# A change to a kernel

A Trainium2 kernel in Tile. Each change is traced through the code before it is run; then its result is given, and at the end why.

## The inputs

From the reference program:

~~~python
D_MODEL = 2048
BATCH = 1
SEQ = 256
DEPTH = 1
MEM_LEN = 256
EPS = 1e-6
POOL_WINDOWS = (2, 4, 8, 16)
POOL_GROUP_DIM = D_MODEL // 8
POOL_DIM = POOL_GROUP_DIM * len(POOL_WINDOWS)
HGRN_DK = 128
HGRN_DV = 128
HGRN_HEADS = D_MODEL // 256
HGRN_DIM = HGRN_HEADS * HGRN_DK
MIX_DIM = POOL_DIM + HGRN_DIM
IN_DIM = POOL_DIM + 4 * HGRN_DIM
CHUNK = 64
XATTN_HEADS = 4
XATTN_HEAD_DIM = D_MODEL // XATTN_HEADS
N_GROUPS = 4
EXPERTS_PER_GROUP = 4
N_EXPERTS = N_GROUPS * EXPERTS_PER_GROUP
TOP_K_INNER = 2
D_EXPERT = D_MODEL // 4
kernel_name = "hybrid_pool_hgrn2_memxattn_hmoe"
_drawn_inputs = setup_inputs
def setup_inputs(seed: int = 0) -> dict:
    key = jax.random.key(seed)
    ks = jax.random.split(key, 24)
    f32 = jnp.float32
    def nrm(k, shape, scale):
        return jax.random.normal(k, shape, f32) * scale
    def gain(k, shape):
        return 1.0 + 0.02 * jax.random.normal(k, shape, f32)
    return {
        "x": nrm(ks[0], (BATCH, SEQ, D_MODEL), 1.0),
        "mem": nrm(ks[1], (BATCH, MEM_LEN, D_MODEL), 1.0),
        "norm_mix": gain(ks[2], (DEPTH, D_MODEL)),
        "w_in": nrm(ks[3], (DEPTH, D_MODEL, IN_DIM), D_MODEL ** -0.5),
        "pool_w": nrm(ks[4], (DEPTH, len(POOL_WINDOWS), POOL_GROUP_DIM, POOL_GROUP_DIM), POOL_GROUP_DIM ** -0.5),
        "pool_scale": gain(ks[5], (DEPTH, POOL_DIM)),
        "hgrn_lb_logits": nrm(ks[6], (DEPTH + 1, HGRN_DIM), 0.5),
        "hgrn_norm": gain(ks[7], (DEPTH, HGRN_DV)),
        "w_out": nrm(ks[8], (DEPTH, MIX_DIM, D_MODEL), MIX_DIM ** -0.5),
        "norm_xattn": gain(ks[9], (DEPTH, D_MODEL)),
        "norm_mem": gain(ks[10], (DEPTH, D_MODEL)),
        "xattn_wq": nrm(ks[11], (DEPTH, D_MODEL, D_MODEL), D_MODEL ** -0.5),
        "xattn_wk": nrm(ks[12], (DEPTH, D_MODEL, D_MODEL), D_MODEL ** -0.5),
        "xattn_wv": nrm(ks[13], (DEPTH, D_MODEL, D_MODEL), D_MODEL ** -0.5),
        "xattn_wo": nrm(ks[14], (DEPTH, D_MODEL, D_MODEL), D_MODEL ** -0.5),
        "norm_ffn": gain(ks[15], (DEPTH, D_MODEL)),
        "router_group": nrm(ks[16], (DEPTH, D_MODEL, N_GROUPS), D_MODEL ** -0.5),
        "router_expert": nrm(ks[17], (DEPTH, D_MODEL, N_EXPERTS), D_MODEL ** -0.5),
        "w_gate": nrm(ks[18], (DEPTH, N_EXPERTS, D_MODEL, D_EXPERT), D_MODEL ** -0.5),
        "w_up": nrm(ks[19], (DEPTH, N_EXPERTS, D_MODEL, D_EXPERT), D_MODEL ** -0.5),
        "w_down": nrm(ks[20], (DEPTH, N_EXPERTS, D_EXPERT, D_MODEL), D_EXPERT ** -0.5),
        "norm_final": gain(ks[21], (D_MODEL,)),
    }
def setup_inputs(seed=0):
    import zlib
    import numpy as np
    out = dict(_drawn_inputs(seed))
    spreads = {}
    factors = {'norm_mix': 2.831,
     'pool_scale': 3.425,
     'hgrn_norm': 3.231,
     'norm_xattn': 4.833,
     'norm_mem': 8.0,
     'norm_ffn': 3.733,
     'norm_final': 2.759}
    for name, (base, spread) in spreads.items():
        noise = np.random.default_rng([zlib.crc32(name.encode()), seed]).standard_normal(out[name].shape)
        drawn = base * np.exp(spread * noise) if base else spread * noise
        out[name] = __import__('jax').numpy.asarray(drawn.astype(out[name].dtype))
    for name, factor in factors.items():
        out[name] = (out[name] * factor).astype(out[name].dtype)
    return out
~~~

## The kernel

This version passes the check below. Parts that the changes do not touch are left out, as marked.

~~~python
import math
from contextlib import ExitStack
import concourse.bass as bass
import concourse.tile as tile
from concourse import mybir
from concourse._compat import with_exitstack
F32 = mybir.dt.float32
F32R = mybir.dt.float32r
I32 = mybir.dt.int32
I8 = mybir.dt.int8
AF = mybir.ActivationFunctionType
OP = mybir.AluOpType
AX = mybir.AxisListType
PSUM = bass.MemoryType.PSUM
D, T, KT, HEADS, DF, NE = 2048, 256, 16, 8, 512, 16
EPS = 1e-6
WINDOWS = (2, 4, 8, 16)
LEVELS = (2, 4, 8, 16, 32, 64, 128)
CAP = 64
WARM = 6
R1, R1B, R2, RAW = 5, 1, 2, 6
SLOTS = R1 + R1B + 1 + R2 + 1
TWO63 = float(2.0 ** 63)
TINY = float(2.0 ** -60)
LAST = (slice(0, 256), slice(256, 384), slice(384, 512))
C_ID, C_ONES, C_IOTA, C_TRI, C_LOW, C_SEL, C_LEV = 0, 128, 256, 320, 448, 464, 484
C_END = C_LEV + 64 * len(LEVELS)
V_MIX, V_XA, V_MEM, V_FFN, V_FIN, V_PS, V_LB0, V_LB1, V_HN, V_END = 0, 16, 32, 48, 64, 80, 88, 96, 104, 105
@with_exitstack
def tile_layer(ctx, tc, a, out, dbg=None):
    nc = tc.nc
    V, S, G, PE, SY = nc.vector, nc.scalar, nc.gpsimd, nc.tensor, nc.sync
    mm = PE.matmul
    def f(ap):
        return ap.bitcast(F32)
    consts = ctx.enter_context(tc.tile_pool(name="consts", bufs=1))
    stat = ctx.enter_context(tc.tile_pool(name="stat", bufs=1))
    raw = ctx.enter_context(tc.tile_pool(name="raw", bufs=4))
    raws = [0]
    dense = ctx.enter_context(ExitStack())
    wp = dense.enter_context(tc.tile_pool(name="wp", bufs=3))
    act2 = dense.enter_context(tc.tile_pool(name="act2", bufs=8))
    dst = dense.enter_context(tc.tile_pool(name="dst", bufs=1))
    half1 = dense.enter_context(ExitStack())
    act1 = half1.enter_context(tc.tile_pool(name="act1", bufs=8))
    attv = dense.enter_context(ExitStack())
    kvv = attv.enter_context(tc.tile_pool(name="kvv", bufs=4))
    wx = attv.enter_context(tc.tile_pool(name="wx", bufs=2))
    kvk = attv.enter_context(tc.tile_pool(name="kvk", bufs=4))
    actB = attv.enter_context(tc.tile_pool(name="actB", bufs=KT))
    pmm = dense.enter_context(tc.tile_pool(name="pmm", bufs=4, space=PSUM))
    psm = dense.enter_context(tc.tile_pool(name="psm", bufs=4, space=PSUM))
    ctx.enter_context(tc.manual_schedule(engines={mybir.EngineType.SP, mybir.EngineType.PE}))
    now, due = [0], []
    def at(d, fn):
        due.append((now[0] + d, len(due), fn))
    def step():
        now[0] += 1
        while True:
            ready = sorted((x for x in due if x[0] <= now[0]), key=lambda x: x[:2])
            if not ready:
                return
            i = due.index(ready[0])
            due[i] = (math.inf,) + due[i][1:]
            ready[0][2]()
    def flush():
        while any(x[0] < math.inf for x in due):
            step()
    pieces, state = [], {"dma": 0, "split": 0}
    rawt, hil = {}, {}
    def add_pieces(ap, order=None):
        i = len(pieces)
        for n in order or range(ap.shape[0]):
            pieces.append(ap[n])
        return i
    def raw_tile():
        n = raws[0] % RAW
        raws[0] += 1
        if n < 4:
            return raw.tile([128, 1024], F32, name="raw")
        return raw.tile([128, 1024], F32, name="rx", bufs=2)
    def load_raw(ap):
        t = raw_tile()
        SY.dma_start(t, ap)
        return t
    def load(n):
        while state["dma"] <= min(n, len(pieces) - 1):
            i = state["dma"]
            rawt[i] = load_raw(pieces[i])
            state["dma"] += 1
    def split_ap(pool, src):
        hi = pool.tile([128, 1024], F32R, name="wh")
        lo = pool.tile([128, 1024], F32R, name="wl")
        S.activation(hi, src, AF.Copy)
        state["ins"] = V.tensor_tensor(lo, src, f(hi), op=OP.subtract).ins
        return hi, lo
    AHEAD = 2
    def weights(i):
        while state["split"] <= min(i + AHEAD, len(pieces) - 1):
            s = state["split"]
            load(s + RAW - 2)
            hil[s] = split_ap(wp, rawt.pop(s))
            state["split"] += 1
        return hil.pop(i)
    def act_tile(pool):
        return pool.tile([128, 2, T], F32R, name="act")
    def actA(kt):
        return act1 if kt < 8 else act2
    def act_scaled(dst, src, col):
        S.activation(dst[:, 0], src, AF.Copy, scale=col)
        V.scalar_tensor_tensor(dst[:, 1], src, col, f(dst[:, 0]), op0=OP.mult, op1=OP.subtract)
    def act_plain(dst, src):
        S.activation(dst[:, 0], src, AF.Copy)
        V.tensor_tensor(dst[:, 1], src, f(dst[:, 0]), op=OP.subtract)
    def mm_tile(w=512):
        return pmm.tile([128, 512], F32, name="mm")[:, :w]
    def sm_tile(w=T):
        return psm.tile([128, 512], F32, name="sm")[:, :w]
    def half_t(ps, i, xs, h, first, last):
        step()
        hi, lo = weights(i)
        for k in range(8):
            sl = slice(128 * k, 128 * k + 128)
            x = xs[8 * h + k]
            mm(ps, hi[:, sl], x.rearrange("p a t -> p (a t)"), start=first and k == 0, stop=False)
        for k in range(8):
            mm(ps[:, :T], lo[:, 128 * k:128 * k + 128], xs[8 * h + k][:, 0], start=False, stop=last and k == 7)
    def joined(dst, ps):
        V.tensor_reduce(dst, ps.rearrange("p (a t) -> p t a", a=2), AX.X, OP.add)
    def proj_t(i0, xs):
        ps = mm_tile()
        for h in range(2):
            half_t(ps, i0 + h, xs, h, h == 0, h == 1)
        return ps
    def proj_n(i0, xs):
        ps = [mm_tile() for _ in range(2)]
# ... lines 137 to 149 left out
    def inv_rms(dst, ps, n):
        S.activation(dst, ps, AF.Ln, bias=eps, scale=1.0 / n)
        S.activation(dst, dst, AF.Exp, scale=-0.5)
    def rms_bcast(dst, sq):
        ps = sm_tile()
        mm(ps, ones, sq, start=True, stop=True)
        inv_rms(dst, ps, D)
    def rms_cols(dst, *sqs):
        ps = sm_tile(2)
        for t in range(2):
            for i, sq in enumerate(sqs):
                mm(ps[:, t:t + 1], sq[:, 128 * t:128 * t + 128], ones[:, :1], start=i == 0,
                   stop=i == len(sqs) - 1)
        inv_rms(dst, ps, D)
    def add_sq(sq, src, kt):
        t = sq if kt == 0 else dst.tile([128, T], F32, name="sqt", bufs=2)
        G.tensor_tensor(t, src, src, op=OP.mult)
        if kt:
            G.tensor_tensor(sq, sq, t, op=OP.add)
    def out_order(n_first):
        o = [(j, 1) for j in range(n_first)] + [(j, 0) for j in range(n_first)]
        return o + [(j, h) for j in range(n_first, KT) for h in (0, 1)]
# ... lines 172 to 181 left out
    vec = consts.tile([128, V_END], F32, name="vec")
# ... lines 183 to 185 left out
    tok = firsts.enter_context(tc.tile_pool(name="tok", bufs=4))
    zero = firsts.enter_context(tc.tile_pool(name="zero", bufs=1)).tile([128, T], F32, name="zero")
    G.memset(zero, 0.0)
    idle = sm_tile()
    for i in range(WARM):
        mm(idle, zero[:, :128], zero, start=True, stop=True)
    def load_tokens(ap):
        t = tok.tile([128, 1024], F32, name="tok")
        SY.dma_start(t, ap)
        return t
    load(0)
    mt = [load_tokens(a["memT"][0])]
    mt.append(load_tokens(a["memT"][1]))
    load(1)
    mt += [load_tokens(a["memT"][c]) for c in (2, 3)]
    load(3)
    lbv = consts.tile([128, 16], F32, name="lbv")
    SY.dma_start(lbv, a["vec"][:, V_LB0:V_LB0 + 16])
    cst = consts.tile([128, C_TRI], F32, name="cst")
    SY.dma_start(cst, a["cst"][:, :C_TRI])
    ident, ones = cst[:, C_ID:C_ID + 128], cst[:, C_ONES:C_ONES + 128]
    iota = cst[:, C_IOTA:C_IOTA + 64]
    eps = consts.tile([128, 1], F32, name="eps")
    V.memset(eps, EPS)
    def normed(pool, load_c, gain, sq):
        xs, held = [], {}
        def src(kt):
            c, k = divmod(kt, 4)
            if k == 0 and c not in held:
                held[c] = load_c(c)
            return held[c][:, 256 * k:256 * k + 256]
        def job(kt):
            x = act_tile(pool(kt))
            act_scaled(x, src(kt), vec[:, gain + kt:gain + kt + 1])
            xs.append(x)
        return (xs, [lambda kt=kt: job(kt) for kt in range(KT)],
                [lambda kt=kt: add_sq(sq, src(kt), kt) for kt in range(KT)])
    def stats(name):
        return (dst.tile([128, T], F32, name=name + "b"), dst.tile([128, 2], F32, name=name + "c"))
    sqm = dst.tile([128, T], F32, name="sqx")
    rmb, rmc = stats("rm")
    m1, jobs, squares = normed(lambda kt: actB, lambda c: mt[c], V_MEM, sqm)
    hil[0] = [wp.tile([128, 1024], F32R, name=n) for n in ("wh", "wl")]
    S.activation(hil[0][0], rawt[0], AF.Copy)
    for j in jobs[:8]:
        j()
    V.tensor_tensor(hil[0][1], rawt.pop(0), f(hil[0][0]), op=OP.subtract)
    state["split"] = 1
    head = [mm_tile() for _ in range(2)]
    half_t(head[0], i_k, m1, 0, True, False)
    for j in jobs[8:]:
        j()
    half_t(head[1], i_k + 1, m1, 0, True, False)
    mark = stat.tile([128, 1], F32, name="mark")
    first = f(hil[3][1])[:, :1]
    late = G.tensor_tensor(mark, first, first, op=OP.mult)
    def behind(j):
        with tc.issue_after(late.ins):
            j()
    for kt, j in enumerate(squares):
        at(2 + kt // 2, lambda j=j: behind(j))
    at(18, lambda: (rms_bcast(rmb, sqm), rms_cols(rmc, sqm)))
    half_t(head[0], i_k + 2, m1, 1, False, True)
    half_t(head[1], i_k + 3, m1, 1, False, True)
    sqx = dst.tile([128, T], F32, name="sqx")
    r1b = dst.tile([128, T], F32, name="r1b")
    h1, xt = [], {}
    def square(kt):
        c, k = divmod(kt, 4)
        if k == 0:
            xt[c] = load_tokens(a["xP"][c])
        add_sq(sqx, xt[c][:, 256 * k:256 * k + 256], kt)
    def normal(kt):
        c, k = divmod(kt, 4)
        x = act_tile(actA(kt))
        n = dst.tile([128, T], F32, name="sqt", bufs=2)
        V.scalar_tensor_tensor(n, xt[c][:, 256 * k:256 * k + 256], vec[:, V_MIX + kt:V_MIX + kt + 1], r1b,
                               op0=OP.mult, op1=OP.mult)
        S.activation(x[:, 0], n, AF.Copy)
        V.tensor_tensor(x[:, 1], n, f(x[:, 0]), op=OP.subtract)
        h1.append(x)
    for kt in range(KT):
        at(14 + kt, lambda kt=kt: square(kt))
    at(33, lambda: rms_bcast(r1b, sqx))
    kts = [None] * 4
    for j in range(KT):
        if j % 4 == 0:
            kts[j // 4] = kvk.tile([128, 1024], F32, name="kk")
        ps = head[j] if j < 2 else proj_t(i_k + 2 * j, m1)
# ... lines 275 to 279 left out
    for b in range(4):
        v = kvv.tile([128, 1024], F32, name="vv")
        ps = proj_n(i_vv + 8 * b, m1)
        for t in range(2):
            S.activation(v[:, 512 * t:512 * t + 512], ps[t], AF.Copy, scale=rmc[:, t:t + 1])
        vts.append(v)
    firsts.close()
    lbt = consts.tile([128, 5, 8], F32, name="lbt")
# ... lines 288 to 302 left out
    hv = mixers.enter_context(tc.tile_pool(name="hv", bufs=1, side="right"))
    v_nat = hv.tile([128, 2, 1024], F32, name="v_nat")
    hg = mixers.enter_context(tc.tile_pool(name="hg", bufs=1))
    lev = hg.tile([128, len(LEVELS) * 64], I8, name="lev")
    lev_raw = raw_tile()[:, :len(LEVELS) * 64]
    SY.dma_start(lev_raw, a["cst"][:, C_LEV:])
    V.tensor_copy(lev, lev_raw)
    for b in range(2):
        ps = proj_n(i_v + 8 * b, h1)
        for t in range(2):
            S.activation(v_nat[:, t, 512 * b:512 * b + 512], ps[t], AF.Copy)
    def sigmoid(dst, src):
        S.activation(dst, src, AF.Exp, scale=-1.0)
        V.tensor_scalar(dst, dst, TWO63, 1.0, op0=OP.min, op1=OP.add)
        S.activation(dst, dst, AF.Ln)
        S.activation(dst, dst, AF.Exp, scale=-1.0)
    def one(name, bufs):
        return hg.tile([128, T], F32, name=name, bufs=bufs)
    def hgrn_head(h):
        base = i_h + 6 * h
        kq = hg.tile([128, 2, T], F32, name="kq", bufs=2)
        ps = proj_t(base, h1)
# ... lines 325 to 332 left out
        for t in range(2):
            ts = slice(128 * t, 128 * t + 128)
            V.tensor_tensor_scan(ca[:, ts], ones, sg[:, ts], 0.0, OP.mult, OP.add)
        ps = proj_t(base + 2, h1)
        x = one("pre", 3)
# ... lines 338 to 343 left out
        ps = proj_t(base + 4, h1)
# ... lines 345 to 347 left out
        sigmoid(sg, x)
        V.scalar_tensor_tensor(gate, sg, vec[:, V_HN:V_HN + 1], x, op0=OP.mult, op1=OP.mult)
    def hgrn_mix(h, kq, ca, gate):
        sc = hg.tile([128, 3, 128], F32, name="sc", bufs=2)
        diag = sc[:, 0:3:2]
        def two(ap):
            return ap.rearrange("p (t n) -> p t n", t=2)
        def self_score():
            ps = sm_tile()
            for t in range(2):
                ts = slice(128 * t, 128 * t + 128)
                mm(ps[:, ts], kq[:, 0, ts], kq[:, 1, ts], start=True, stop=True)
            V.tensor_tensor(diag, two(ps), ident[:, None, :].to_broadcast([128, 2, 128]), op=OP.mult)
        xls = {}
        def scaled(li):
            e, xl = one("e", 4), one("xl", 6)
            xls[li] = xl
            if li == len(LEVELS):
                V.tensor_tensor(e[:, :128], ca[:, 127:128].to_broadcast([128, 128]), ca[:, :128], op=OP.subtract)
                S.activation(e[:, :128], e[:, :128], AF.Exp)
# ... lines 368 to 371 left out
            B = LEVELS[li]
            nb, hb = T // B, B // 2
            av, ev, xv = (t.rearrange("p (n b) -> p n b", b=B) for t in (ca, e, xl))
            V.tensor_tensor(ev, av, av[:, :, hb - 1:hb].to_broadcast([128, nb, B]), op=OP.subtract)
            S.activation(ev[:, :, :hb], ev[:, :, :hb], AF.Exp, scale=-1.0)
            S.activation(ev[:, :, hb:], ev[:, :, hb:], AF.Exp)
            for s in range(2):
# ... lines 379 to 381 left out
        def late(ap, B):
            if len(ap.shape) == 3:
                return ap.rearrange("p t (n b) -> p t n b", b=B)[:, :, :, B // 2:]
            return ap.rearrange("p (n b) -> p n b", b=B)[:, :, B // 2:]
        def score4(li):
            four = sm_tile(512)
            pss = [(i, four[:, 128 * (i - li):128 * (i - li) + 128]) for i in range(li, li + 4)]
            for i, ps in pss:
                xl = xls.pop(i)
                if i == len(LEVELS):
                    mm(ps, xl[:, :128], xl[:, 128:], start=True, stop=True)
                    continue
                B = LEVELS[i]
                for t in range(2):
                    ts = slice(128 * t, 128 * t + 128)
                    mm(ps[:, 64 * t:64 * t + 64].rearrange("p (n b) -> p n b", b=B // 2), xl[:, ts], late(xl[:, ts], B),
                       start=True, stop=True)
            for i, ps in pss:
                if i == len(LEVELS):
                    S.activation(sc[:, 1], ps, AF.Copy)
                    continue
                h2 = LEVELS[i] // 2
# ... lines 404 to 407 left out
        def value():
            vs = slice(128 * h, 128 * h + 128)
            po = sm_tile()
            mm(po, v_nat[:, 0, vs], sc[:, 0:2].rearrange("p a b -> p (a b)"), start=True, stop=False)
            mm(po[:, 128:], v_nat[:, 1, vs], sc[:, 2], start=False, stop=True)
            sq = one("post", 3)
            S.activation(sq, po, AF.Square)
            hold.update(po=po, sq=sq)
        def norm():
            pr = sm_tile()
            mm(pr, ones, hold["sq"], start=True, stop=True)
            r = one("post", 3)
            inv_rms(r, pr, 128)
            G.tensor_tensor(r, r, gate, op=OP.mult)
            o = one("post", 3)
            V.tensor_tensor(o, hold["po"], r, op=OP.mult)
            m = act_tile(actB)
            act_plain(m, o)
            mix[8 + h] = m
        at(5, self_score)
        for li in range(len(LEVELS) + 1):
            at(1 + li // 2, lambda li=li: scaled(li))
            if li % 4 == 0:
# ... lines 431 to 436 left out
    def pool_load(b):
        bands[b] = split_ap(wx, load_raw(a["pool"][2 * b]))[0].rearrange("p (w t n) -> p w t n", w=2, t=2)
    def pool_load2(b):
        pws[b] = split_ap(wx, load_raw(a["pool"][2 * b + 1]))
    pls = {}
    def pool_mean(g):
# ... lines 443 to 446 left out
        for c in range(2):
# ... lines 448 to 454 left out
            ph = hg.tile([128, T], F32R, name="xl", bufs=6)
            pw = hg.tile([128, T], F32R, name="e", bufs=4)
            S.activation(ph, pf, AF.Copy)
            V.tensor_tensor(pw, pf, f(ph), op=OP.subtract)
            pls[g].append((ph, pw))
    def pool_map(g):
        b, w = divmod(g, 2)
        hi, lo = pws[b]
        for d in range(2):
# ... lines 464 to 472 left out
            j = 2 * g + d
            act_scaled(m, ps, vec[:, V_PS + j:V_PS + j + 1])
            mix[j] = m
    def means(b):
        pool_mean(2 * b)
        pool_mean(2 * b + 1)
    def maps(b):
        pool_map(2 * b)
        pool_map(2 * b + 1)
# ... lines 482 to 484 left out
        ps = proj_n(i_u + 8 * b, h1)
# ... lines 486 to 498 left out
    def added(j, ps):
        for o in (0, T):
            V.tensor_tensor(xT[:, j], xT[:, j], ps[:, o:o + T], op=OP.add)
    sq2 = dst.tile([128, T], F32, name="sqx")
    h2 = []
    op, finish = {}, []
    for n, (j, h) in enumerate(o_order):
# ... lines 506 to 509 left out
        if n == 4:
            assert not any(x[0] < math.inf for x in due)
            mixers.close()
            keep = ctx.enter_context(tc.tile_pool(name="keep", bufs=1, side="right"))
            xT = keep.tile([128, KT, T], F32, name="xT")
            for c in range(4):
                SY.dma_start(xT[:, 4 * c:4 * c + 4].rearrange("p k t -> p (k t)"), a["xP"][c])
        if not first:
            finish.append(j)
        while xT is not None and finish:
            jj = finish.pop(0)
            ps = op[jj]
            added(jj, ps)
            x = act_tile(actA(jj))
            act_scaled(x, xT[:, jj], vec[:, V_XA + jj:V_XA + jj + 1])
            h2.append(x)
            add_sq(sq2, xT[:, jj], jj)
    atts = attv.enter_context(ExitStack())
    att = atts.enter_context(tc.tile_pool(name="attn", bufs=1))
    r2c = dst.tile([128, 2], F32, name="r2c")
    def q_scale():
        rms_cols(r2c, sq2)
        V.tensor_scalar(r2c, r2c, 512.0 ** -0.5, None, op0=OP.mult)
    at(4, q_scale)
    sm = [att.tile([128, 4, T], F32, name=f"sm{t}") for t in range(2)]
    red = att.tile([128, 2, 4, 4], F32, name="red")
    ksp, vsp, pTs, qts = {}, {}, {}, {}
    def k_split(h):
        ksp[h] = split_ap(wx, kts[h])
    def v_split(h):
        vsp[h] = split_ap(wx, vts[h])
    def scores(h):
        hi, lo = ksp[h]
        for t in range(2):
# ... lines 544 to 555 left out
            V.tensor_scalar(c[0], c[0], r2c[:, t:t + 1], -1.0, op0=OP.mult, op1=OP.mult)
            S.activation(s, s, AF.Exp, bias=c[0], scale=r2c[:, t:t + 1], accum_out=c[1])
            V.reciprocal(c[2], c[1])
            V.tensor_scalar(s, s, c[2], None, op0=OP.mult)
    def turn(h):
        pT = psm.tile([128, 2, T], F32, name="sm")
        for t in range(2):
            for m in range(2):
                PE.transpose(pT[:, m, 128 * t:128 * t + 128], sm[t][:, h, 128 * m:128 * m + 128], ident)
        p = att.tile([128, 2, 2, T], F32R, name="pT", bufs=2)
        S.activation(p[:, 0], pT, AF.Copy)
        V.tensor_tensor(p[:, 1], pT, f(p[:, 0]), op=OP.subtract)
        pTs[h] = p
    o2 = []
    def values(h):
        p = pTs[h]
        hi, lo = vsp[h]
        for j in range(4):
# ... lines 574 to 580 left out
            act_plain(x, ps)
            o2.append(x)
    k_split(0)
    for h in range(4):
        qts[h] = []
        for j in range(4):
            ps = proj_t(i_q + 2 * (4 * h + j), h2)
            q = act_tile(actB)
            qf = dst.tile([128, T], F32, name="sqt", bufs=2)
            joined(qf, ps)
            act_plain(q, qf)
            qts[h].append(q)
        if h < 3:
            at(2, lambda h=h: scores(h))
# ... lines 595 to 599 left out
    values(0)
    v_split(1)
    scores(3)
    v_split(2)
    values(1)
    at(1, lambda: v_split(3))
    at(2, lambda: turn(2))
    at(3, lambda: (values(2), turn(3)))
    at(4, lambda: values(3))
    order = []
    for g in range(NE // 4):
        for q in range(4):
            order += [a[n][p, q] for p in (2 * g, 2 * g + 1) for n in ("w_gate", "w_up")]
        order += [a["w_down"][p, c] for p in (2 * g, 2 * g + 1) for c in range(4)]
    rings, parts, units, taken = {}, [0], [], [0]
    slots = [0]
    def slot():
        n = slots[0] % SLOTS
        slots[0] += 1
        if n == R1 + R1B:
            return [raw.tile([128, 1024], F32, name="raw") for _ in range(4)], None
        if n == SLOTS - 1:
            t = keep.tile([128, KT, T], F32, name="xT").rearrange("p k t -> p (k t)")
        else:
            r = "ring1" if n < R1 else "ring1b" if n < R1 + R1B else "ring2"
            t = rings[r].tile([128, 4096], F32, name="wpiece")
        return [t[:, 1024 * i:1024 * i + 1024] for i in range(4)], t
    def fetch(n, halves=False):
        while parts[0] < min(n, 2 * len(order)):
            i, h = divmod(parts[0], 2)
            parts[0] += 1
            if h == 0:
                units.append(slot())
            quarters, whole = units[i]
            if i == len(order) - 1:
                if h == 1:
                    for c in LAST:
                        SY.dma_start(whole[:, 8 * c.start:8 * c.stop], a["w_last"][:, 8 * c.start:8 * c.stop])
            elif whole is None:
                for j in (2 * h, 2 * h + 1):
                    SY.dma_start(quarters[j].rearrange("p (k n) -> p k n", n=512),
                                 order[i][:, h, 2 * (j % 2):2 * (j % 2) + 2])
            elif halves:
                SY.dma_start(whole[:, 2048 * h:2048 * h + 2048].rearrange("p (k n) -> p k n", n=512), order[i][:, h])
            elif h == 0:
                SY.dma_start(whole.rearrange("p (s k n) -> p s k n", s=2, n=512), order[i])
    def unit():
        i = taken[0]
        taken[0] += 1
        fetch(2 * i + 2)
        quarters = units[i][0]
        if i == len(order) - 1:
            whole = units[i][1]
            return lambda s, k, c: whole[:, 8 * c.start:8 * c.stop].rearrange("p (i n) -> p i n", i=8)[:, 4 * s + k]
        return lambda s, k: quarters[2 * s + k // 2][:, 512 * (k % 2):512 * (k % 2) + 512]
    sq3 = dst.tile([128, T], F32, name="sqx")
    def group_logits(g):
        for c in range(4):
            mm(pl4[32 * c:32 * c + 32], rtg[:, 4 * g + c], xT[:, 4 * g + c], start=g == 0, stop=g == 2)
    def fold_logits():
        S.activation(l4, pl4, AF.Copy)
        for t in range(2):
            mm(pl[:, t], l4[:, 128 * t:128 * t + 128], sel, start=t == 0, stop=False, skip_group_check=True)
    def logits(j):
        for t in range(2):
            mm(pl[:, t], xT[:, j, 128 * t:128 * t + 128], rtg[:, j, :20], start=False, stop=j == KT - 1,
               skip_group_check=True)
    def to_rows(j, pt=None):
        pt = sm_tile() if pt is None else pt
        for t in range(2):
            ts = slice(128 * t, 128 * t + 128)
            PE.transpose(pt[:, ts], xT[:, j, ts], ident)
        S.activation(hn[:, :, 128 * j:128 * j + 128], pt.rearrange("p (t n) -> p t n", t=2), AF.Copy)
    opened = None
    for n, (j, h) in enumerate(wo_order):
        ps = mm_tile()
        half_t(ps, i_wo + n, o2, h, True, True)
        added(j, ps)
        if opened is None and len(o2) == KT:
            attv.close()
            hnp = ctx.enter_context(tc.tile_pool(name="hnp", bufs=1, side="right"))
            hn = hnp.tile([128, 2, D], F32, name="hn")
            rt = ctx.enter_context(tc.tile_pool(name="route", bufs=1, side="right"))
            rings["ring1"] = ctx.enter_context(tc.tile_pool(name="ring1", bufs=R1, side="right", reuse_waits="tile"))
            dr = ctx.enter_context(tc.tile_pool(name="dr", bufs=1, space=bass.MemoryType.DRAM))
            xs = dr.tile([128, KT, T], F32, name="xs")
            opened = n
        if n == KT - 1:
            half1.close()
            rings["ring1b"] = ctx.enter_context(tc.tile_pool(name="ring1b", bufs=R1B, side="right", reuse_waits="tile"))
        if n == KT + 1:
            rtd = dense.enter_context(tc.tile_pool(name="rtd", bufs=1))
            rtr = rtd.tile([128, KT, 20], F32, name="rtr")
            SY.dma_start(rtr.rearrange("p k n -> p (k n)"), a["rt"])
            rtg = rtd.tile([128, KT, 32], F32, name="rtg")
            G.memset(rtg, 0.0)
            V.tensor_tensor(rtg[:, :, :20], rtr, vec[:, V_FFN:V_FFN + KT, None].to_broadcast([128, KT, 20]),
                            op=OP.mult)
            trior = dst.tile([128, 256], F32R, name="rmb")
            cst2 = rtd.tile([128, C_LEV - C_TRI], F32, name="cst2")
            SY.dma_start(cst2, a["cst"][:, C_TRI:C_LEV])
            low, sel = cst2[:, 128:144], cst2[:, 144:164]
            S.activation(trior[:, :128], ones, AF.Copy)
            S.activation(trior[:, 128:], cst2[:, :128], AF.Copy)
            l4 = dst.tile([128, T], F32, name="r1b")
            pl4 = sm_tile()
            pl = sm_tile(40).rearrange("p (t n) -> p t n", t=2)
        if h == 1:
            if j % 2 and j < KT - 1:
                at(2, lambda j=j: SY.dma_start(xs[:, j - 1:j + 1], xT[:, j - 1:j + 1]))
            if j < KT - 1:
# ... lines 711 to 718 left out
            else:
                sql = dst.tile([128, T], F32, name="sqt", bufs=2)
                S.activation(sql, xT[:, j], AF.Square)
        if opened is not None:
            early = min(1 + 3 * (n - opened + 1) // 7, 2 * R1 if n <= KT else 2 * (R1 + R1B))
            fetch(early if n < 2 * KT - 3 else 2 * (R1 + R1B) + 2, halves=True)
    flush()
    logits(KT - 1)
    r3c = stat.tile([128, 2], F32, name="r3c")
# ... lines 728 to 732 left out
    sets = rt.tile([128, 10, 4], F32, name="sets")
    V.tensor_copy(sets, pl.rearrange("p t (s e) -> p (t s) e", e=4))
    gt, eq = (rtd.tile([128, 10, 4, 4], F32, name=n) for n in ("gt", "eq"))
# ... lines 736 to 740 left out
    place = rt.tile([128, 2, 5, 4], F32, name="place")
    V.tensor_reduce(place.rearrange("p t s e -> p (t s) e"), gt, AX.X, OP.add)
    ohg = rt.tile([128, 2, 4], F32, name="ohg")
    V.tensor_scalar(ohg, place[:, :, 0], 0.0, None, op0=OP.is_equal)
    pe = place[:, :, 1:5]
    def each(ap):
        return ap[:, :, :, None].to_broadcast([128, 2, 4, 4])
    mask = rtd.tile([128, 2, 4, 4], F32R, name="mask")
# ... lines 749 to 751 left out
    pk = sm_tile(32)
    mm(pk, tri_r, masks, start=True, stop=False, skip_group_check=True)
    mm(pk[:, 16:], ones_r, masks[:, :16], start=False, stop=True, skip_group_check=True)
    pos = rt.tile([128, 2, NE], F32, name="pos")
    placed = V.scalar_tensor_tensor(pos.rearrange("p t e -> p (t e)"), pk, 1.0, f(masks), op0=OP.add, op1=OP.mult)
    pn = sm_tile(16)
    mm(pn, ones_r, masks[:, :16], start=True, stop=False)
    mm(pn, ones_r, masks[:, 16:], start=False, stop=True)
    for j in range(8, KT):
        to_rows(j)
    most, mosti = rt.tile([128, 1], F32, name="most"), rt.tile([128, 1], I32, name="mosti")
# ... lines 763 to 766 left out
    def rows_split(q, i):
        t = raw.tile([128, 2, 2, 256], F32R, name="rx", bufs=2)
        o = 512 * q + 256 * i
        src = hn[:, :, o:o + 256]
        S.activation(t[:, 0], src, AF.Copy)
        V.tensor_tensor(t[:, 1], src, f(t[:, 0]), op=OP.subtract)
        return t
    with tc.high_priority(), tc.issue_after(masked.ins):
        firsts2 = [rows_split(0, i) for i in range(2)]
    def weights_of():
        scratch, used = ew.tile([128, 512], F32, name="yl"), [0]
        def small(n):
            used[0] += n
            return scratch[:, used[0] - n:used[0]]
# ... lines 781 to 790 left out
        for t in range(2):
            r = r3c[:, t:t + 1]
            S.activation(eg[:, t], val[:, 5 * t], AF.Exp, scale=r, accum_out=pg[:, t:t + 1])
            S.activation(c2[:, t], two[:, t, 1:], AF.Exp, scale=r)
        V.tensor_scalar(c1, c2, 1.0, None, op0=OP.add)
        V.tensor_tensor(c1, c1, pg[:, :, None].to_broadcast([128, 2, 4]), op=OP.mult)
# ... lines 797 to 799 left out
        comb, more = rt.tile([128, 2, NE], F32, name="comb"), small(32).rearrange("p (t g e) -> p t g e", t=2, g=4)
# ... lines 801 to 803 left out
        V.tensor_tensor(c4, c4, more, op=OP.add)
        return comb
    rings["ring2"] = ctx.enter_context(tc.tile_pool(name="ring2", bufs=R2, reuse_waits="tile"))
    ew = ctx.enter_context(tc.tile_pool(name="ew", bufs=1, reuse_waits="tile"))
    pgu = ctx.enter_context(tc.tile_pool(name="pgu", bufs=4, space=PSUM, reuse_waits="tile"))
    pdn = ctx.enter_context(tc.tile_pool(name="pdn", bufs=2, space=PSUM, reuse_waits="tile"))
    pms = ctx.enter_context(tc.tile_pool(name="pms", bufs=2, space=PSUM, reuse_waits="tile"))
    fetch(2 * (SLOTS - 1))
    SY.dma_start(xs[:, KT - 2:], xT[:, KT - 2:])
    fetch(2 * SLOTS)
    HS = (slice(0, 64), slice(64, 128))
    ssq = rt.tile([128, 2, 6], F32, name="ssq")
    def square_sum(t, i, c):
        junk = ew.tile([128, DF], F32, name="sg", bufs=2)[:, :c.stop - c.start]
        S.activation(junk, hn[:, t, c], AF.Square, accum_out=ssq[:, t, i:i + 1])
    def gain_rows(quarters):
        for c in range(4):
            d = quarters[2 + c % 2][:, :512].rearrange("p (k n) -> p k n", n=128)
            for k in range(4):
                S.activation(d[:, k], ident, AF.Copy, scale=vec[:, V_FIN + 4 * c + k:V_FIN + 4 * c + k + 1])
            ps = pgu.tile([128, 512], F32, name="gu")
            mm(ps, ones, d.rearrange("p k n -> p (k n)"), start=True, stop=True)
            S.activation(quarters[c // 2][:, 512 * (c % 2):512 * (c % 2) + 512], ps, AF.Copy)
        return [quarters[c // 2][:, 512 * (c % 2):512 * (c % 2) + 512] for c in range(4)]
    def gains(c):
        for t in range(2):
            G.tensor_tensor(fo[:, t, 512 * c:512 * c + 512], hn[:, t, 512 * c:512 * c + 512], gain[c], op=OP.mult)
    def final_norm(fo, gain, n, gained):
        tot, r = (rt.tile([128, 2], F32, name=x, bufs=2) for x in ("tot", "fin"))
        V.tensor_reduce(tot, ssq[:, :, :n], AX.X, OP.add)
        inv_rms(r, tot, D)
        for t, c, e in ((0, 0, S), (1, 2, V), (0, 1, S), (0, 2, V), (0, 3, V), (1, 0, S), (1, 3, V), (1, 1, V)):
            o, x, rc = fo[:, t, 512 * c:512 * c + 512], hn[:, t, 512 * c:512 * c + 512], r[:, t:t + 1]
            if c not in gained:
                V.scalar_tensor_tensor(o, x, rc, gain[c], op0=OP.mult, op1=OP.mult)
            elif e is S:
                S.activation(o, o, AF.Copy, scale=rc)
            else:
                V.tensor_scalar(o, o, rc, None, op0=OP.mult)
            SY.dma_start(out[:, t, 512 * c:512 * c + 512], o)
    def onehot(g):
        oh = ew.tile([128, 2, 256], F32R, name="oh")
        for t in range(2):
            V.tensor_tensor(oh[:, t].rearrange("p (s n) -> p s n", s=4),
                            iota[:, None, :].to_broadcast([128, 4, 64]),
                            pos[:, t, 4 * g:4 * g + 4, None].to_broadcast([128, 4, 64]), op=OP.is_equal)
        return oh
    def gather(h, q, i, oh, hl=None):
        hl = hl or rows_split(q, i)
        ps = pms.tile([128, 2, 256], F32, name="ms")
        for j in range(2):
            sl = slice(128 * j, 128 * j + 128)
            for n in range(4):
                t, part = divmod(n, 2)
                mm(ps[:, j], hl[:, part, t, sl], oh[:, t], start=n == 0, stop=n == 3)
        k = V_FFN + 4 * q + 2 * i
        V.tensor_tensor(h[:, 2 * i:2 * i + 2], ps, vec[:, k:k + 2, None].to_broadcast([128, 2, 256]), op=OP.mult)
    def slots_of(g, b, oh):
        cw = pms.tile([128, 512], F32, name="ms")
# ... lines 863 to 866 left out
        cwt = rt.tile([128, 3], F32, name="cwt", bufs=4)
        V.tensor_copy(cwt[:, 0:2], cw[:, 0:2])
        V.tensor_scalar(cwt[:, 2:3], cw[:, 1:2], -1.0, None, op0=OP.mult)
        pt = pms.tile([128, 4, 128], F32, name="ms")
        for t in range(2):
            PE.transpose(pt[:, t], f(oh[:, t, 128 * b:128 * b + 128]), ident)
        ocT = ew.tile([128, T], F32R, name="ocT", bufs=2)
        V.tensor_copy(ocT, pt[:, 0:2].rearrange("p a b -> p (a b)"))
        return cwt, ocT
    def hidden(pg, pu, cwt):
        sg = ew.tile([128, DF], F32, name="sg", bufs=2)
        S.activation(sg, pg, AF.Exp, scale=cwt[:, 2:3])
        V.tensor_scalar(sg, sg, TWO63, 1.0, op0=OP.min, op1=OP.add)
        S.activation(sg, sg, AF.Ln)
        S.activation(sg, sg, AF.Exp, scale=-1.0)
        V.scalar_tensor_tensor(sg, pg, cwt[:, 1:2], sg, op0=OP.mult, op1=OP.mult)
        V.scalar_tensor_tensor(sg, pu, cwt[:, 1:2], sg, op0=OP.mult, op1=OP.mult)
        return sg
    def new_h():
        return ew.tile([128, 4, 256], F32, name="hgT", bufs=2)
    def scatter(ocT, last, c, cols, yh, yl):
        w = cols.stop - cols.start
        n = 1 if w == 512 else 2
        o = 512 * c + cols.start
        for t0 in range(0, 2, n):
            ps = pms.tile([128, 512], F32, name="ms")[:, :n * w].rearrange("p (t n) -> p t n", t=n)
            for i in range(n):
                to = ocT[:, 128 * (t0 + i):128 * (t0 + i) + 128]
                mm(ps[:, i], to, yh, start=True, stop=False)
                mm(ps[:, i], to, yl, start=False, stop=True)
            x = hn[:, t0:t0 + n, o:o + w]
            V.tensor_tensor(x, x, ps, op=OP.add)
            if last:
                for t in range(t0, t0 + n):
                    square_sum(t, sums[c, cols.start], slice(o, o + w))
    sums = {k: i for i, k in enumerate([(0, 0), (1, 0), (2, 0)] + [(3, c.start) for c in LAST])}
    with tc.issue_after(placed.ins):
        oh = onehot(0)
    hs = {0: new_h()}
    for i in range(2):
        gather(hs[0], 0, i, oh, firsts2[i])
    comb = weights_of()
    cr = rt.tile([128, 2, NE, 2], F32, name="cr")
    V.tensor_copy(cr[:, :, :, 0], comb)
    V.tensor_copy(cr[:, :, :, 1], r3c[:, :, None].to_broadcast([128, 2, NE]))
    before = []
    for g in range(NE // 4):
        acc = [[pgu.tile([128, 512], F32, name="gu") for _ in range(2)] for _ in range(2)]
        sgs = [None, None]
        for q in range(4):
            h = hs.pop(q)
            more = [] if q == 3 or q + 1 in hs else [0, 1]
            if more:
                hs[q + 1] = new_h()
            for b in range(2):
                for ps in acc[b]:
                    w = unit()
                    for k in range(4):
                        kt = 4 * q + k
                        for s in range(2):
                            o = 128 * b + 64 * s
                            mm(ps[HS[s]], h[:, k, o:o + 64], w(s, k), start=kt == 0, stop=kt == KT - 1)
                    if before:
                        scatter(*before.pop())
                    if more:
                        gather(hs[q + 1], q + 1, more.pop(0), oh)
                if q == 3:
                    sgs[b] = hidden(*acc[b], places[b][0])
            if q == 2:
                places = [slots_of(g, b, oh) for b in range(2)]
        more = []
        if g < NE // 4 - 1:
            oh = onehot(g + 1)
            more = [(q, i) for q in range(2) for i in range(2)]
        def gather_next():
            if more:
                q, i = more.pop(0)
                if i == 0:
                    hs[q] = new_h()
                gather(hs[q], q, i, oh)
        def turned(b, pool, name):
            pt = pms.tile([128, 4, 128], F32, name="ms")
            for k in range(4):
                PE.transpose(pt[:, k], sgs[b][:, 128 * k:128 * k + 128], ident)
            hT = pool.tile([128, 1024] if name == "hgT" else [128, 512], F32, name=name, bufs=2)
            hT = hT[:, :512].rearrange("p (a b) -> p a b", a=4)
            S.activation(hT, pt, AF.Copy)
            return hT
        end = g == NE // 4 - 1
        hT = turned(0, ew, "sg")
        for b in range(2):
            last = end and b == 1
            cwt, ocT = places[b]
            gather_next()
            if end and b == 0:
                fetch(2 * len(order))
                gain = gain_rows(slot()[0])
                fo = slot()[1].rearrange("p (t n) -> p t n", t=2)
            for c in range(4):
                w = unit()
                for cols in LAST if last and c == 3 else (slice(0, 512),):
                    ps = pdn.tile([128, 512], F32, name="dn")[:, cols]
                    for k in range(4):
                        for s in range(2):
                            mm(ps[HS[s]], hT[:, k, HS[s]], w(s, k, cols) if last and c == 3 else w(s, k),
                               start=k == 0, stop=k == 3)
                    if before:
                        scatter(*before.pop())
                    if last and 0 < c < 3:
                        gains(c - 1)
                    if last and c == 3 and cols.start == 0:
                        gains(2)
                    if cols.start == 256:
                        yh, yl = (ew.tile([128, 1024], F32R, name="hgT", bufs=2)[:, cols] for _ in range(2))
                    else:
                        yh, yl = (ew.tile([128, 512], F32R, name=n)[:, cols] for n in ("yh", "yl"))
                    S.activation(yh, ps, AF.Copy, scale=cwt[:, 0:1])
                    V.scalar_tensor_tensor(yl, ps, cwt[:, 0:1], f(yh), op0=OP.mult, op1=OP.subtract)
                    before.append((ocT, last, c, cols, yh, yl))
                    if c == 1 and not last:
                        gather_next()
                if b == 0 and c == (2 if end else 3):
                    hT1 = turned(1, ew, "hgT" if end else "sg")
            hT = hT1
    scatter(*before.pop())
    final_norm(fo, gain, 6, (0, 1, 2))
    def overflow():
        co = rt.tile([128, 2, NE], F32, name="ohr")
        V.tensor_scalar(co, pos, float(CAP) + 0.5, None, op0=OP.is_gt)
        V.tensor_tensor(co, co, comb, op=OP.mult)
        cd = dr.tile([NE // 2, 2, T], F32, name="cd")
        cT = ew.tile([16, T], F32, name="yh")
        for t in range(2):
            ps = pms.tile([128, 512], F32, name="ms")
            PE.transpose(ps[:16, :128], co[:, t], ident)
            V.tensor_copy(cT[:, 128 * t:128 * t + 128], ps[:16, :128])
        SY.dma_start(cd.rearrange("a b t -> (a b) t"), cT)
        h8 = rings["ring1"].tile([128, 4096], F32, name="wpiece").rearrange("p (k t) -> p k t", t=T)
        SY.dma_start(h8, xs)
        ps = pgu.tile([128, 512], F32, name="gu")[:, :T]
        for kt in range(KT):
            sq = ew.tile([128, T], F32, name="sg", bufs=2)
            S.activation(sq, h8[:, kt], AF.Square)
            mm(ps, ones, sq, start=kt == 0, stop=kt == KT - 1)
        r3b = ew.tile([128, T], F32, name="yl")
        inv_rms(r3b, ps, D)
        hT = [h8[:, kt] for kt in range(KT)]
        for kt, h in enumerate(hT):
            V.scalar_tensor_tensor(h, h, vec[:, V_FFN + kt:V_FFN + kt + 1], r3b, op0=OP.mult, op1=OP.mult)
        with tc.For_i(0, NE // 2, 1) as e:
            def w8(name, q, s):
                t = rings["ring1"].tile([128, 4096], F32, name="wpiece").rearrange("p (q k n) -> p q k n", q=2, k=4)
                for i in range(2):
                    SY.dma_start(t[:, i], a[name][bass.ds(e, 1), q + i, :, s].rearrange("o p k f -> (o p) k f"))
                return [t[:, 0], t[:, 1]]
            for s in range(2):
                cb = ew.tile([128, T], F32, name="ocT", bufs=2)
                SY.dma_start(cb, cd[bass.ds(e, 1), s].partition_broadcast(128))
                hd = [raw.tile([128, 1024], F32, name="raw")[:, :512].rearrange("p (k t) -> p k t", t=T)
                      for _ in range(2)]
                for name in ("w_gate", "w_up"):
                    ws = w8(name, 0, s) + w8(name, 2, s)
                    for ft in range(4):
                        ps = pms.tile([128, 512], F32, name="ms")[:, :T]
# ... lines 1031 to 1034 left out
                        if name == "w_gate":
                            sg = ew.tile([128, T], F32, name="sg", bufs=2)
# ... lines 1037 to 1040 left out
                            V.tensor_tensor(h, h, ps, op=OP.mult)
                for c in range(4):
                    if c % 2 == 0:
                        wd = w8("w_down", c, s)
                    w = wd[c % 2]
                    for t in range(2):
                        ps = pms.tile([128, 512], F32, name="ms")
                        for k in range(4):
                            mm(ps, hd[k // 2][:, k % 2, 128 * t:128 * t + 128], w[:, k], start=k == 0, stop=k == 3)
                        x = hn[:, t, 512 * c:512 * c + 512]
                        V.tensor_tensor(x, x, ps, op=OP.add)
        for t in range(2):
            for c in range(4):
                square_sum(t, c, slice(512 * c, 512 * c + 512))
        whole = rings["ring1"].tile([128, 4096], F32, name="wpiece")
        rows = gain_rows([raw.tile([128, 1024], F32, name="raw") for _ in range(4)])
        final_norm(whole.rearrange("p (t n) -> p t n", t=2), rows, 4, ())
    nmost = nc.values_load(mosti[0:1, 0:1], min_val=0, max_val=T)
    with tc.If(nmost > CAP):
        overflow()
def _constants():
    import numpy as np
    i = np.arange(128)
    cst = np.zeros((128, C_END), np.float32)
    cst[:, C_ID:C_ID + 128] = np.eye(128)
    cst[:, C_ONES:C_ONES + 128] = 1.0
    cst[:, C_TRI:C_TRI + 128] = i[:, None] < i[None, :]
    cst[:, C_IOTA:C_IOTA + 64] = np.arange(1, 65)[None]
    e = np.arange(4)
    cst[:, C_LOW:C_LOW + 16] = (e[None, :] < e[:, None]).reshape(1, 16)
    cst[:, C_SEL:C_SEL + 20] = i[:, None] % 32 == np.arange(20)[None]
# ... lines 1072 to 1085 left out
def _still(w):
    import numpy as np
    k, n = w.shape
    return np.ascontiguousarray(
        w.reshape(2, 8, 128, n // 128, 128).transpose(3, 0, 2, 1, 4)).reshape(n // 64, 128, 1024)
def _moving(w):
    import numpy as np
    k, n = w.shape
    return np.ascontiguousarray(
        w.reshape(8, 2, 128, n // 512, 512).transpose(3, 0, 2, 1, 4)).reshape(n // 64, 128, 1024)
def _arrays(inp):
    import numpy as np
    A = {k: np.asarray(v) for k, v in inp.items()}
    def cols(g):
        return g.reshape(-1, 128).T
# ... lines 1101 to 1105 left out
    rt = rt.reshape(KT, 128, 20).transpose(1, 0, 2).reshape(128, KT * 20)
    vec = np.concatenate([cols(A["norm_mix"][0]), cols(A["norm_xattn"][0]), cols(A["norm_mem"][0]),
                          cols(A["norm_ffn"][0]), cols(A["norm_final"]), cols(A["pool_scale"][0]),
                          cols(A["hgrn_lb_logits"][0]), cols(A["hgrn_lb_logits"][1]),
                          cols(A["hgrn_norm"][0])], 1)
    cst, band, icnt = _constants()
    pw = A["pool_w"][0].reshape(2, 2, 2, 128, 256).transpose(0, 3, 1, 2, 4).reshape(2, 128, 1024)
    r = {"xP": x, "vec": vec, "rt": rt, "cst": cst, "pool": np.stack([band, pw], 1).reshape(4, 128, 1024), "icnt": icnt, "memT": m,
         "w_u": _moving(w_in[:, :1024]), "w_i": _moving(w_in[:, 3072:4096]), "w_h": _still(w_h),
         "w_k": _still(A["xattn_wk"][0]), "w_out": _still(A["w_out"][0]), "w_q": _still(A["xattn_wq"][0]),
         "w_v": _moving(A["xattn_wv"][0]), "w_o": _still(A["xattn_wo"][0]),
         "w_gate": A["w_gate"][0].reshape(NE // 2, 2, 4, 4, 128, DF).transpose(0, 2, 4, 1, 3, 5),
         "w_up": A["w_up"][0].reshape(NE // 2, 2, 4, 4, 128, DF).transpose(0, 2, 4, 1, 3, 5),
         "w_down": A["w_down"][0].reshape(NE // 2, 2, 4, 128, 4, 512).transpose(0, 4, 3, 1, 2, 5)}
    wl = r["w_down"][-1, 3].reshape(128, 8, 512)
    r["w_last"] = np.concatenate([wl[:, :, c].reshape(128, -1) for c in LAST], 1)
    return {k: np.ascontiguousarray(v) for k, v in r.items()}
def kernel(**inputs):
# ... lines 1124 to 1128 left out
    aps = {k[3:-5]: nc.dram_tensor(k, v.shape, mybir.dt.from_np(v.dtype), kind="ExternalInput").ap()
           for k, v in arrays.items()}
    out = nc.dram_tensor("out_0_dram", (128, 2, D), F32, kind="ExternalOutput").ap()
# ... lines 1132 to 1137 left out
~~~

## The check

Each version is built for the chip and then run in the instruction-level simulator with its race detector on. The run must end, and the outputs must be finite and agree with the reference within bounds. A version can fail by a data race, a semaphore race, a deadlock, NaN or inf, wrong values, a read of memory that it has not written, or a refusal by the build. The simulator fills memory that was never written with NaN and refuses most reads of bytes that still belong to an earlier tile. Tile gives a tile its slot at its first write; tiles of one tag take their slots in the order in which the code first writes them, while other ready work may be reordered; a deadlock over slots is found when the kernel is built.

## Change 1, to the kernel above

~~~diff
--- before.py
+++ after.py
@@ -612,8 +612,10 @@
             order += [a[n][p, q] for p in (2 * g, 2 * g + 1) for n in ("w_gate", "w_up")]
         order += [a["w_down"][p, c] for p in (2 * g, 2 * g + 1) for c in range(4)]
     rings, parts, units, taken = {}, [0], [], [0]
-    slots = [0]
+    slots, kept = [0], []
     def slot():
+        while slots[0] % SLOTS in kept:
+            slots[0] += 1
         n = slots[0] % SLOTS
         slots[0] += 1
         if n == R1 + R1B:
@@ -816,15 +818,15 @@
     def square_sum(t, i, c):
         junk = ew.tile([128, DF], F32, name="sg", bufs=2)[:, :c.stop - c.start]
         S.activation(junk, hn[:, t, c], AF.Square, accum_out=ssq[:, t, i:i + 1])
-    def gain_rows(quarters):
-        for c in range(4):
-            d = quarters[2 + c % 2][:, :512].rearrange("p (k n) -> p k n", n=128)
-            for k in range(4):
-                S.activation(d[:, k], ident, AF.Copy, scale=vec[:, V_FIN + 4 * c + k:V_FIN + 4 * c + k + 1])
-            ps = pgu.tile([128, 512], F32, name="gu")
-            mm(ps, ones, d.rearrange("p k n -> p (k n)"), start=True, stop=True)
-            S.activation(quarters[c // 2][:, 512 * (c % 2):512 * (c % 2) + 512], ps, AF.Copy)
-        return [quarters[c // 2][:, 512 * (c % 2):512 * (c % 2) + 512] for c in range(4)]
+    def gain_rows(c, quarters):
+        d = quarters[2 + c % 2][:, :512].rearrange("p (k n) -> p k n", n=128)
+        for k in range(4):
+            S.activation(d[:, k], ident, AF.Copy, scale=vec[:, V_FIN + 4 * c + k:V_FIN + 4 * c + k + 1])
+        ps = pdn.tile([128, 512], F32, name="dn")
+        mm(ps, ones, d.rearrange("p k n -> p (k n)"), start=True, stop=True)
+        g = quarters[c // 2][:, 512 * (c % 2):512 * (c % 2) + 512]
+        S.activation(g, ps, AF.Copy)
+        return g
     def gains(c):
         for t in range(2):
             G.tensor_tensor(fo[:, t, 512 * c:512 * c + 512], hn[:, t, 512 * c:512 * c + 512], gain[c], op=OP.mult)
@@ -909,7 +911,7 @@
     cr = rt.tile([128, 2, NE, 2], F32, name="cr")
     V.tensor_copy(cr[:, :, :, 0], comb)
     V.tensor_copy(cr[:, :, :, 1], r3c[:, :, None].to_broadcast([128, 2, NE]))
-    before = []
+    before, gain = [], None
     for g in range(NE // 4):
         acc = [[pgu.tile([128, 512], F32, name="gu") for _ in range(2)] for _ in range(2)]
         sgs = [None, None]
@@ -930,6 +932,12 @@
                         scatter(*before.pop())
                     if more:
                         gather(hs[q + 1], q + 1, more.pop(0), oh)
+                    if g == NE // 4 - 1 and taken[0] % SLOTS == R1 + R1B and gain is None:
+                        spare = slot()[0]
+                        fo = slot()[1].rearrange("p (t n) -> p t n", t=2)
+                        gain, kept[:] = [], [R1 + R1B, R1 + R1B + 1]
+                    if g == NE // 4 - 1 and q == 3:
+                        gain.append(gain_rows(len(gain), spare))
                 if q == 3:
                     sgs[b] = hidden(*acc[b], places[b][0])
             if q == 2:
@@ -958,10 +966,6 @@
             last = end and b == 1
             cwt, ocT = places[b]
             gather_next()
-            if end and b == 0:
-                fetch(2 * len(order))
-                gain = gain_rows(slot()[0])
-                fo = slot()[1].rearrange("p (t n) -> p t n", t=2)
             for c in range(4):
                 w = unit()
                 for cols in LAST if last and c == 3 else (slice(0, 512),):
@@ -1053,7 +1057,8 @@
             for c in range(4):
                 square_sum(t, c, slice(512 * c, 512 * c + 512))
         whole = rings["ring1"].tile([128, 4096], F32, name="wpiece")
-        rows = gain_rows([raw.tile([128, 1024], F32, name="raw") for _ in range(4)])
+        quarters = [raw.tile([128, 1024], F32, name="raw") for _ in range(4)]
+        rows = [gain_rows(c, quarters) for c in range(4)]
         final_norm(whole.rearrange("p (t n) -> p t n", t=2), rows, 4, ())
     nmost = nc.values_load(mosti[0:1, 0:1], min_val=0, max_val=T)
     with tc.If(nmost > CAP):
~~~

### Trace

1. The diff by hunk.
   - `slot()` gains a list `kept`, and `while slots[0] % SLOTS in kept` skips those slot numbers.
   - `gain_rows(c, quarters)` does one column block per call, and its PSUM tile moves from `pgu` tag `gu` to `pdn` tag `dn`.
   - `before, gain = [], None` initialises `gain`.
   - The gate/up loop of the last group takes `spare` and `fo`, sets `kept`, and at `q == 3` appends one `gain_rows` result per unit.
   - The block at `end and b == 0` goes: `fetch(2 * len(order))`, `gain_rows(slot()[0])`, `fo = slot()[1]`.
   - `overflow` builds `quarters` and calls `gain_rows` four times. That function is partly left out, but the changed lines are printed.

2. Slot numbers. `SLOTS = 5 + 1 + 1 + 2 + 1 = 10`: 0-4 are `ring1`, 5 is `ring1b`, 6 is the four `raw` quarters, 7 and 8 are `ring2`, 9 is the `xT` tile. `order` has 4 × (16 + 8) = 96 entries. `fetch(2 * SLOTS)` makes units 0 to 9; after that `unit()` with `fetch(2 * i + 2)` makes exactly unit i. So for i from 10 to 75, `slots[0]` equals `taken[0]` after each `unit()`.

3. When does the new condition fire? Group 3 starts at taken = 72. After the first `unit()` taken is 73, then 74, 75, 76; 76 % 10 = 6 = `R1 + R1B`. This is q = 0, b = 1, second `ps`. `slots[0]` is 76, so `slot()[0]` is slot 6, a list of four quarters, and the next `slot()` is number 77, slot 7, where `[1]` is a whole [128, 4096] tile. `.rearrange` on it is legal, and it is not the `None` that slot 6 would give. Then `kept` is [6, 7] and `slots[0]` is 78.

4. Units after that: 76 → slot 8, 77 → 9, 78-82 → 0-4, 83 → 5. `slots[0]` is then 86; 86 and 87 are skipped. 84 → 8, 85 → 9, 86-90 → 0-4, 91 → 5; 96 and 97 are skipped; 92 → 8, 93 → 9, 94 → 0, 95 → 1. Does the last unit still have a `whole`? Slot 1 is `ring1`, so `whole[:, 8 * c.start:8 * c.stop]` works as it did from slot 5. `units.append(slot())` stays the only append, so `units[i]` matches `order[i]`; the two extra `slot()` calls do not append.

5. Could `fo` and `ring2` deadlock? `ring2` has two buffers under tag `wpiece`. The `fo` tile() call is made at taken = 76, but its first write is `gains(0)` at `last` and c = 1, after unit 93. Code order of first writes: 67, 68, 76, 84, 92, `fo`. Unit 76 takes the place of 67, 84 that of 68, 92 that of 76, and `fo` that of 84. Units 84-87 belong to q = 3, whose matmuls stand on PE before the down phase. When `fo` is written, only 92 can still hold a buffer. Each needed release precedes its claimant in PE order, so no cycle forms. Since the slot is given at first write, the early tile() call holds nothing.

6. The other rings. `ring1b` has one buffer: units 83, 91, each waiting for its predecessor (75 and 83). `xT`: 77, 85, 93. `ring1`: 78-82, 86-90, 94, 95, five buffers. SP issues units in order and PE consumes them in order. For its buffer, a unit's DMA waits only for units at least eight earlier, so SP cannot block something PE needs first.

7. The removed `fetch(2 * len(order))`: who now loads 88 to 95? `unit()` calls `fetch(2 * i + 2)` before returning the quarters, so each DMA is traced before its matmuls. For i = 95 the count is 192 = 2 × 96, so h = 1 is reached and the three `w_last` pieces are loaded. No other SP work lies between until the `out` DMAs of `final_norm`.

8. The `raw` quarters. Their previous holder is unit 66 (slot 6), a down unit of group 2, whose matmuls are before group 3 on PE. With slot 6 in `kept`, no other `raw`-tag tile is made before `overflow`. First writes go quarters[2], [0], [3], [1] over c = 0, 1, 2, the same sequence as the old four-trip loop. `rx` has its own tag.

9. Is every gain row written before it is read? At q = 3 there are 2 × 2 trips, so `len(gain)` is 0, 1, 2, 3. c = 0 uses d in quarters[2] and result in quarters[0][:512]; c = 1 uses quarters[3] and quarters[0][512:]; c = 2 quarters[2] and quarters[1][:512]; c = 3 quarters[3] and quarters[1][512:]. The rewrite of quarters[2] at c = 2 follows the c = 0 matmul that reads it, a WAR that Tile tracks. `gains(0)` to `gains(2)` and `final_norm` come later, with four entries present.

10. PSUM: `pgu` 4 + `pdn` 2 + `pms` 2 fills 8 banks. Entering q = 3 all four `gu` tiles are open accumulations, and the new row goes to a `dn` bank. Can `start=True` disturb the open groups? The Trainium skill (PSUM page) says the first matmul's clear covers only the 2 KiB bank of its output, and [128, 512] F32 is one whole other bank. The `dn` tiles of group 2 are released by their `yh`/`yl` reads, which need only completed matmuls.

11. Could PE and ACT wait on each other here? PE order at b = 0 is acc ps0, row 0, acc ps1, row 1. Row 0 waits for four ACT copies that need only `ident`, `vec` and a free quarter. The result copy waits for row 0. Row 2 needs the `dn` bank of row 0, freed by its copy. `hidden(0)` reads `acc[0]`, complete before row 1 or needing only matmuls ahead of it. If ACT puts the `Exp` of `hidden` ahead of row 1's copies, that `Exp` needs acc ps0, which precedes row 1. Its `Ln` needs only that `Exp` and a VectorE step. The edges all point backwards.

12. Operands: ACT reads PSUM and writes SBUF F32; `ones` and `d` are F32 with shapes [128, 128] and [128, 512]. `gains` runs on GpSimd over `fo`, `hn` and `gain[c]`, all SBUF, so the PSUM ban does not arise. Inner `g`, `ps` and `c` are local to `gain_rows`, so the loop's `g` and `ps` are untouched; `gains` closes over `gain` and `fo`, which are set by then.

13. `overflow`: the four rows go one at a time through `pdn`, whose last tiles were drained by `yh`/`yl`. The list passed to `final_norm` has four entries. Nothing there depends on `kept`, since it calls `raw.tile` directly.

14. Weighing. The riskiest new access is the late first write of `fo` while later `ring2` tiles 76, 84 and 92 are created under the same tag. It closes by `gains(c - 1)` standing after unit 93, with unit 84 already consumed. Values are those of the old gain rows, computed earlier, and no fault was found. The forecast is that this version passes; the remaining doubt is how the builder treats a tile created early and written late in a `reuse_waits` pool.

Verdict before the run: it passes the check (chance of passing: 88 in 100).

### Result

The version passed the check. It also gave the right result on a Trainium2 chip.

## Why change 1 passed

A near version deadlocked:

~~~text
DeadlockException: Deadlock detected!
Tile raw_9888 (needed by I-9892, InstDMACopy from kernel.py::640) is waiting for a slot of tag 'raw' (without tag= or offset=, a tile's tag is its name) of pool 'raw' (bufs=4); all of that tag's slots are held by raw_9483, raw_9484, raw_9886, raw_9887.
If the tiles on a line above must be live at the same time, raise bufs= for their tag or give some of them another tag.
  line 1135, in kernel: with tile.TileContext(nc) as tc:
~~~

From that version to this one:

~~~diff
--- before.py
+++ after.py
@@ -613,6 +613,8 @@
         order += [a["w_down"][p, c] for p in (2 * g, 2 * g + 1) for c in range(4)]
     rings, parts, units, taken = {}, [0], [], [0]
-    slots = [0]
+    slots, kept = [0], []
     def slot():
+        while slots[0] % SLOTS in kept:
+            slots[0] += 1
         n = slots[0] % SLOTS
         slots[0] += 1
@@ -934,5 +936,5 @@
                         spare = slot()[0]
                         fo = slot()[1].rearrange("p (t n) -> p t n", t=2)
-                        gain = []
+                        gain, kept[:] = [], [R1 + R1B, R1 + R1B + 1]
                     if g == NE // 4 - 1 and q == 3:
                         gain.append(gain_rows(len(gain), spare))
~~~

The change could most easily have broken in the `raw` quarters. `spare` is slot 6, and its first two quarters hold the gain rows until `gains` and `final_norm` read them. The lines that keep it right are `while slots[0] % SLOTS in kept` and `kept[:] = ... [R1 + R1B, R1 + R1B + 1]`. They skip numbers 86/87 and 96/97, so no later weight unit takes `raw` tiles or slot 7.

The near version lacks them, so unit i takes number i + 2 from unit 76 on, and numbers 86 and 96 give units 84 and 94 the `raw` quarters. The message shows `raw_9888`, needed by the DMA I-9892, with `raw_9483`, `raw_9484`, `raw_9886` and `raw_9887` holding all four slots.

Likely `raw_9483` and `raw_9484` are `spare`'s first two quarters, and the other three named tiles belong to unit 94, because unit 84's DMA stands before `spare`'s first write. Row 1 is last read by `gains(1)` and row 3 by `final_norm`. Both follow unit 94's matmuls, so neither quarter can be released.

The deciding rule, one slot per live tile of a tag, comes from the message. The near version stopped in the build; this one passed in the simulator and was right on the chip.

The trace in hindsight. Step 8 decided it, with step 4's recount: with slot 6 in `kept`, no further `raw` tile is made before `overflow`, so the gain rows keep their quarters. Recounted: unit 76 at slot 8, 84 at 8, 94 at 0, 95 at 1; `ring2` first writes 67, 68, 76, 84, 92, `fo`.

Step 14 ranked the late first write of `fo` as the riskiest access; the near run failed in `raw` instead, which step 8 had closed. The doubt about a tile created early and written late in a `reuse_waits` pool is settled for this kernel by the pass. Step 13 rests partly on `overflow`, which is partly left out.

To carry over. When a long-lived buffer is taken from a rotating slot scheme earlier than before, count the later units by hand and check that none reuses its slot before the buffer's last reader, especially where that reader stands behind the unit's own matmuls.
